# A change to a kernel

A Trainium2 kernel in Tile. Each change is traced through the code before it is run; then its result is given, and at the end why.

## The inputs

From the reference program:

~~~python
D_MODEL = 1024
BATCH = 1
SEQ = 512
DEPTH = 2
N_MIXERS = 2
N_GLA_LAYERS = (DEPTH + 1) // 2
N_ATTN_LAYERS = DEPTH // 2
GRID_W = 64
GLA_HEADS = 4
GLA_KEY_DIM = D_MODEL // 2
GLA_VAL_DIM = D_MODEL
GLA_DK = GLA_KEY_DIM // GLA_HEADS
GLA_DV = GLA_VAL_DIM // GLA_HEADS
GLA_GATE_RANK = 16
GLA_GATE_NORMALIZER = 16.0
GLA_CHUNK = 64
GLA_IN_DIM = 2 * GLA_KEY_DIM + 2 * GLA_VAL_DIM + 2 * GLA_GATE_RANK
ATTN_HEAD_DIM = 128
ATTN_Q_HEADS = D_MODEL // ATTN_HEAD_DIM
ATTN_KV_HEADS = 2
ATTN_GROUP = ATTN_Q_HEADS // ATTN_KV_HEADS
ATTN_QKV_DIM = (ATTN_Q_HEADS + 2 * ATTN_KV_HEADS) * ATTN_HEAD_DIM
QUERY_BLOCK = 128
ROPE_THETA = 10000.0
ROPE_PAIRS_PER_AXIS = ATTN_HEAD_DIM // 4
D_FF = 2816
CONV_WIDTH = 3
NORM_EPS = 1e-6
kernel_name = 'hybrid_gla_gqa2drope_convffn_encoder'
_drawn_inputs = setup_inputs
def setup_inputs(seed: int = 0) -> dict:
    key = jax.random.key(seed)
    ks = jax.random.split(key, 20)
    nrm = lambda k, shape, s: jax.random.normal(k, shape, jnp.float32) * s
    NG, NA = N_GLA_LAYERS, N_ATTN_LAYERS
    return {
        'x': nrm(ks[0], (BATCH, SEQ, D_MODEL), 1.0),
        'norm_mix': 1.0 + nrm(ks[1], (DEPTH, D_MODEL), 0.01),
        'norm_ffn': 1.0 + nrm(ks[2], (DEPTH, D_MODEL), 0.01),
        'gla_w_in': nrm(ks[3], (NG, D_MODEL, GLA_IN_DIM), D_MODEL ** -0.5),
        'gla_w_gate_up_f': nrm(ks[4], (NG, GLA_GATE_RANK, GLA_KEY_DIM), GLA_GATE_RANK ** -0.5),
        'gla_b_gate_f': nrm(ks[5], (NG, GLA_KEY_DIM), 0.1),
        'gla_w_gate_up_b': nrm(ks[6], (NG, GLA_GATE_RANK, GLA_KEY_DIM), GLA_GATE_RANK ** -0.5),
        'gla_b_gate_b': nrm(ks[7], (NG, GLA_KEY_DIM), 0.1),
        'gla_norm': 1.0 + nrm(ks[8], (NG, GLA_DV), 0.01),
        'gla_w_out': nrm(ks[9], (NG, GLA_VAL_DIM, D_MODEL), GLA_VAL_DIM ** -0.5),
        'attn_w_qkv': nrm(ks[10], (NA, D_MODEL, ATTN_QKV_DIM), D_MODEL ** -0.5),
        'attn_q_norm': 1.0 + nrm(ks[11], (NA, ATTN_HEAD_DIM), 0.01),
        'attn_k_norm': 1.0 + nrm(ks[12], (NA, ATTN_HEAD_DIM), 0.01),
        'attn_w_out': nrm(ks[13], (NA, ATTN_Q_HEADS * ATTN_HEAD_DIM, D_MODEL),
                          (ATTN_Q_HEADS * ATTN_HEAD_DIM) ** -0.5),
        'ffn_w_up': nrm(ks[14], (DEPTH, D_MODEL, 2 * D_FF), D_MODEL ** -0.5),
        'ffn_w_conv': nrm(ks[15], (DEPTH, CONV_WIDTH, 2 * D_FF), CONV_WIDTH ** -0.5),
        'ffn_b_conv': nrm(ks[16], (DEPTH, 2 * D_FF), 0.01),
        'ffn_w_down': nrm(ks[17], (DEPTH, D_FF, D_MODEL), D_FF ** -0.5),
    }
def setup_inputs(seed=0):
    import zlib
    import numpy as np
    out = dict(_drawn_inputs(seed))
    spreads = {}
    factors = {'norm_mix': 4.313,
     'norm_ffn': 5.795,
     'gla_b_gate_f': 2.853,
     'gla_b_gate_b': 2.903,
     'gla_norm': 8.0,
     'attn_q_norm': 38.552,
     'attn_k_norm': 45.035,
     'ffn_b_conv': 16.48}
    for name, (base, spread) in spreads.items():
        noise = np.random.default_rng([zlib.crc32(name.encode()), seed]).standard_normal(out[name].shape)
        drawn = base * np.exp(spread * noise) if base else spread * noise
        out[name] = __import__('jax').numpy.asarray(drawn.astype(out[name].dtype))
    for name, factor in factors.items():
        out[name] = (out[name] * factor).astype(out[name].dtype)
    return out
~~~

## The kernel

This version passes the check below. Parts that the changes do not touch are left out, as marked.

~~~python
import collections
from contextlib import ExitStack
import concourse.bass as bass
from concourse import mybir
from concourse._compat import with_exitstack
from concourse.masks import make_identity, make_lower_triangular
F32 = mybir.dt.float32
F32R = mybir.dt.float32r
U8 = mybir.dt.uint8
AF = mybir.ActivationFunctionType
ALU = mybir.AluOpType
P = 128
S = 512
D = 1024
KC = D // P
NT = S // P
EPS = 1e-6
GH, DK, DV = 4, 128, 256
CHUNK = 64
QH, HD = 8, 128
DFF = 2816
FC = DFF // P
SEG_BANKS = (("acc", "acc", "pt", "pt"), ("s", "s", "acc", "acc"), ("acc", "pt", "pt", "s"), ("s", "acc", "acc", "acc"))
GATE_STEPS, GATE_LAG = (0, 2, 5, 7, 10, 12, 15, 17), 2
LAGS = (4, 6)
Q_STEPS = {1: (0, (4,) * 4), 2: (4, (3, 3, 2, 2, 2, 2, 2)), 3: (11, (2,) * 8)}
Q_READY = {1: (4, (3, 3, 2, 1, 1, 0, 1)), 2: (11, (3, 2, 2, 1, 1, 1, 0, 1)), 3: (19, (3, 2, 2, 1, 1, 1, 0, 1))}
O_STEPS = (22, 23, 25, 27, 29, 31, 32, 33, 34, 35, 36, 37)
PC_NORM = 0
PC_BG = PC_NORM + 32
PC_QK = PC_BG + 8
PC_N = PC_QK + 4
@with_exitstack
def hybrid_encoder_kernel(
    ctx: ExitStack,
# ... lines 36 to 42 left out
    scan_mask: bass.AP,
    w_vg: bass.AP,
    w_r: bass.AP,
    w_kq: bass.AP,
# ... lines 47 to 53 left out
):
    nc = tc.nc
    pe, act, dve, pool, sync = nc.tensor, nc.scalar, nc.vector, nc.gpsimd, nc.sync
    mm = pe.matmul
    cp = ctx.enter_context(tc.tile_pool(name="cp", bufs=1))
    sp = ctx.enter_context(tc.tile_pool(name="sp", bufs=1))
    pp = ctx.enter_context(tc.tile_pool(name="pp", bufs=1, space=bass.MemoryType.PSUM))
    uid = [0]
    def nm(s):
        uid[0] += 1
        return f"{s}{uid[0]}"
    PS = {"acc": 3, "s": 2, "pt": 2, "po": 1}
    def bank(tag, n):
        return pp.tile([P, S], F32, tag=tag, bufs=PS[tag], name=nm(n))
    def pair(tag, bufs, dt, n):
        return sp.tile([P, 2 * S], dt, tag=tag, bufs=bufs, name=nm(n))
    def big(dt, n):
        return pair("g", 22, dt, n)
    def tmp(tag, n, w=S):
        return sp.tile([P, w], F32, tag=tag, bufs={"u": 4, "t": 6, "sq": 3}[tag], name=nm(n))
    def tiny(w, n, tag="tiny"):
        return sp.tile([P, 8], F32, tag=tag, bufs={"tiny": 36, "tiny2": 4}[tag], name=nm(n))[:, :w]
    x = [cp.tile([P, S], F32, name=f"x{c}") for c in range(KC)]
    prm = cp.tile([P, PC_N], F32, name="prm")
    class Weights:
        def __init__(self):
            self.todo, self.made, self.raw, self.by_dma, self.pending = [], {}, {}, [], []
        def add(self, src):
            for i in range(src.shape[0]):
                self.todo += [(src, i, 0), (src, i, 1)]
        def make(self, key):
            src, i, h = key
            if h == 0 and (id(src), i) not in self.raw:
                t = sp.tile([P, 4 * S], F32, tag="raw", bufs=2, name=nm("raw"))
                sync.dma_start(t, src[i])
                self.raw[id(src), i] = t
            r = self.raw[id(src), i][:, h * 2 * S : (h + 1) * 2 * S]
            hi, lo = pair("wh", 3, F32R, "wh"), pair("wl", 3, F32R, "wl")
            if any(src is a and i < n for a, n in self.by_dma):
                act.activation(hi, r, AF.Copy)
                act.activation(lo, r, AF.Copy, scale=-1.0)
                self.pending.append((lo, r))
            else:
                self.split(hi, lo, r, 2 if src is w_vg and i < 2 else 1, src is w_vg and i == 0 and h == 0)
            self.made[id(src), i, h] = (hi, lo)
        def flush(self):
            for lo, r in self.pending:
                pool.dma_start(lo.bitcast(F32), r, accum_op=ALU.add)
            self.pending = []
        def split(self, hi, lo, r, pieces, first):
            n = 2 * S // pieces
            for q in range(pieces):
                sl = slice(q * n, (q + 1) * n)
                if first and q == 0:
                    dve.tensor_copy(hi[:, sl], r[:, sl])
                else:
                    act.activation(hi[:, sl], r[:, sl], AF.Copy)
                dve.tensor_tensor(lo[:, sl], r[:, sl], hi[:, sl].bitcast(F32), ALU.subtract)
        def half(self, src, n):
            key = (id(src), n // 2, n % 2)
            self.flush()
            while key not in self.made:
                self.make(self.todo.pop(0))
            if self.todo:
                self.make(self.todo.pop(0))
            return self.made.pop(key)
    W = Weights()
    up = [w_up[i] for i in range(2)]
    down = [w_down[i] for i in range(2)]
    for a in (w_vg, w_kq, w_gout, up[0], down[0]):
        W.add(a)
    qk_order = [w_akq[i : i + 1] for i in range(w_akq.shape[0])]
    for a in qk_order[:2] + [w_av] + qk_order[2:] + [w_aout, up[1], down[1]]:
        W.add(a)
    W.by_dma += [(a, 1) for a in qk_order + [w_av]] + [(w_aout, 2)]
    act.dma_start(prm, par)
    raw = [sp.tile([P, 4 * S], F32, tag="raw", bufs=2, name=f"first{i}") for i in range(2)]
    for c in range(KC):
        sync.dma_start(x[c], xT[c * P : (c + 1) * P, :])
        r = slice((c % 4) * S, (c % 4 + 1) * S)
        sync.dma_start(raw[c // 4][:, r], w_vg[c // 4, :, r])
        W.raw[id(w_vg), c // 4] = raw[c // 4]
    eye = tmp("sq", "eye")[:, :P]
    make_identity(nc, eye)
    identr = cp.tile([P, P], F32R, name="ident")
    dve.tensor_copy(identr, eye)
    ident = identr.bitcast(F32)
    two = tmp("u", "two")
    dve.memset(two[:, :P], 2.0 ** -5)
    dve.memset(two[:, P : 2 * P], -(2.0 ** -6))
    warm = bank("po", "warm")
    for i in range(8):
        mm(warm[:, :P], two[:, :P], two[:, P : 2 * P], start=i == 0, stop=i == 7)
    halfneg = cp.tile([P, 8], F32, name="halfneg")
    dve.tensor_copy(halfneg, warm[:, :8])
    ones = cp.tile([P, 1], F32, name="ones")
    dve.memset(ones, 1.0 / D)
    bd = cp.tile([P, 2], F32, name="bd")
    dve.memset(bd, 0.0)
    dve.memset(bd[0:64, 0:1], 1.0 / HD)
    dve.memset(bd[64:128, 1:2], 1.0 / HD)
    def rsqrt_eps(src, w, n, scale=None, tag="tiny"):
        t = tiny(w, n, tag)
        if scale is None:
            dve.tensor_scalar(t, src, EPS, None, ALU.add)
        else:
            dve.tensor_scalar(t, src, scale, EPS, ALU.mult, ALU.add)
        r = tiny(w, n, tag)
        pool.tensor_tensor(r, t, halfneg[:, :w], ALU.pow)
        return r
    def bcast_rows(cols):
        ps = bank("po", "bc")
        for j in range(NT):
            pe.transpose(ps[:, j * P : (j + 1) * P], cols[j], ident)
        return ps
    class Norm:
        def __init__(self, idx):
            self.idx = idx
            self.ss = None
            self.hl = [None] * KC
            self.done = 0
        def chunk(self, c, late=False):
            self.high(c)
            self.low(c)
            if not late:
                self.square(c)
        def weight(self, c):
            return prm[:, PC_NORM + self.idx * KC + c : PC_NORM + self.idx * KC + c + 1]
        def high(self, c):
            t = pair("xhl", 8, F32R, "xhl")
            act.activation(t[:, :S], x[c], AF.Copy, scale=self.weight(c))
            self.hl[c] = (t[:, :S], t[:, S:])
        def low(self, c):
            hi, lo = self.hl[c]
            dve.scalar_tensor_tensor(lo, x[c], self.weight(c), hi.bitcast(F32), ALU.mult, ALU.subtract)
        def square(self, c):
            q = tmp("sq", "sq")
            act.activation(q, x[c], AF.Square)
            if self.ss is None:
                self.ss = q
            else:
                dve.tensor_tensor(self.ss, self.ss, q, ALU.add)
            self.done += 1
        def tokens(self):
            assert self.done == KC
            ps = bank("po", "ms")
            for j in range(NT):
                mm(ps[:, j : j + 1], self.ss[:, j * P : (j + 1) * P], ones, start=True, stop=True)
            self.ms = ps[:, :NT]
            r = rsqrt_eps(self.ms, NT, "rtok")
            self.rtok = cp.tile([P, NT], F32, name=nm("rtok"))
            dve.tensor_copy(self.rtok, r)
        def rows(self):
            b = bcast_rows([self.rtok[:, j : j + 1].to_broadcast([P, P]) for j in range(NT)])
            self.R = sp.tile([P, S], F32, tag="R", bufs=1, name=nm("R"))
            dve.tensor_copy(self.R, b)
    def mm3(ps, wh, wl, mh, ml, start, stop):
        mm(ps, wh, mh, start=start, stop=False)
        mm(ps, wh, ml, start=False, stop=False)
        mm(ps, wl, mh, start=False, stop=stop)
    def feature_steps(wh, wl, hl, ps):
        for k in range(KC):
            sl = slice(k * P, (k + 1) * P)
            mm3(ps, wh[:, sl], wl[:, sl], *hl[k], k == 0, k == KC - 1)
            if k == 2:
                W.flush()
            yield
    def feature_tile(*a):
        for _ in feature_steps(*a):
            pass
    def token_steps(src, i0, hl, ps, width, per_half):
        for hf in range(KC // per_half):
            wh, wl = W.half(src, i0 + hf)
# ... lines 227 to 239 left out
    def token_tiles(*a):
        for _ in token_steps(*a):
            pass
    def out_steps(src, hl, nxt):
        pss, ws = {}, {}
        def part(ng, ks):
            if ng not in pss:
                pss[ng] = [bank("s" if ng % 2 else "acc", "op") for _ in range(2)]
            for k in ks:
                hf, kk = divmod(k, 4)
                if (ng, hf) not in ws:
                    ws[ng, hf] = W.half(src, ng * 2 + hf)
                wh, wl = ws[ng, hf]
                for i, (wt, mv) in enumerate(((wh, hl[k][0]), (wh, hl[k][1]), (wl, hl[k][0]))):
                    for n in range(2):
                        sl = slice((kk * 2 + n) * P, (kk * 2 + n + 1) * P)
                        mm(pss[ng][n], wt[:, sl], mv, start=k == 0 and i == 0, stop=k == KC - 1 and i == 2)
                W.flush()
                yield
        def end(ng):
            for n in range(2):
                c = ng * 2 + n
                dve.tensor_tensor(x[c], x[c], pss[ng][n], ALU.add)
                nxt.chunk(c)
        yield from part(0, range(6))
        yield from part(1, range(6))
        for ng in range(2):
            yield from part(ng, (6, 7))
            end(ng)
        for ng in (2, 3):
            yield from part(ng, range(KC))
            end(ng)
    def gla(norm, nxt):
# ... lines 273 to 281 left out
        g = [big(F32, "g") for _ in range(NT)]
        def seg(i, between=None):
            ps = [bank(tag, "vg") for tag in SEG_BANKS[i]]
            for n, _ in enumerate(token_steps(w_vg, i * 4, norm.hl, ps, S, 2)):
                if between is not None:
                    between(n)
            return ps
        def seg_out(ps, dst, h):
            for j in range(NT):
                o = dst[j][:, h * S : (h + 1) * S]
                r = norm.rtok[:, j : j + 1]
                dve.tensor_scalar(o, ps[j], r, None, ALU.mult)
        ps = seg(0)
# ... lines 295 to 300 left out
        smask = cp.tile([P, P], U8, name="smask")
# ... lines 302 to 304 left out
        cw = cp.tile([P, 2 * 2 * FC * 4], F32, name="cw")
        rraw = sp.tile([P, KC * 32], F32, tag="sq", bufs=3, name="rraw")
# ... lines 307 to 309 left out
        rw4 = rw.rearrange("p (k o c) -> p k o c", k=KC, o=4)
        act.activation(rw4[:, :, 0:3, :], rv.to_broadcast([P, KC, 3, 32]), AF.Copy)
        dve.tensor_tensor(rw4[:, :, 3:4, :], rv, rw4[:, :, 0:1, :].bitcast(F32), ALU.subtract)
        graw = sp.tile([P, 4 * S], F32, tag="raw", bufs=2, name="graw")
        for i in range(4):
            sync.dma_start(graw[i * 32 : (i + 1) * 32, : 2 * S], w_gate)
        gst = big(F32R, "gst")
        act.activation(gst, graw[:, : 2 * S], AF.Copy)
        pool.tensor_tensor(gst[64:96, :], graw[64:96, : 2 * S], gst[64:96, :].bitcast(F32), ALU.subtract)
        rp = bank("acc", "rp")
        for k in range(KC):
            for i in range(2):
                mm(rp, rw[:, k * P : (k + 1) * P], norm.hl[k][i], start=k == 0 and i == 0, stop=k == KC - 1 and i == 1)
        norm.rows()
        rf = tmp("u", "rf")
        dve.tensor_tensor(rf, rp, norm.R, ALU.mult)
        rst = sp.tile([P, S], F32R, tag="u", bufs=4, name="rst")
        act.activation(rst, rf, AF.Copy)
        dve.tensor_tensor(rst[32:64, :], rf[32:64, :], rst[32:64, :].bitcast(F32), ALU.subtract)
        EK, FK = {}, {}
        act.preload_act_table_set("natural_log_exp_and_others")
        def gate(n):
            h, d = divmod(n, 2)
            z = bank("po", "z")
            col = (d * GH + h) * P
            mm(z, gst[:, col : col + P], rst, start=True, stop=True)
            b = prm[:, PC_BG + d * GH + h : PC_BG + d * GH + h + 1]
            a = tmp("u", "ga")
            act.activation(a, z, AF.Abs, bias=b)
            m = tmp("u", "gm")
            dve.tensor_scalar(m, z, b, 0.0, ALU.add, ALU.min)
            act.activation(a, a, AF.Exp, scale=-1.0)
            act.activation(a, a, AF.Ln, bias=1.0)
            pool.tensor_tensor(m, m, a, ALU.subtract)
# ... lines 344 to 364 left out
        gates = [gate(n) for n in range(2 * GH)]
        def beside(n):
            for lag in (GATE_LAG, 0):
                if n - lag in GATE_STEPS:
                    next(gates[GATE_STEPS.index(n - lag)], None)
# ... lines 370 to 412 left out
            def upper():
                dve.copy_predicated(at3, msk, banks[1].rearrange("p (s c) -> p s c", c=P))
# ... lines 415 to 460 left out
        def tail(h):
            for c in (2 * h, 2 * h + 1):
                tp = bank("pt", "tp")
                for s in range(NT):
                    pe.transpose(tp[:, s * P : (s + 1) * P], g[s][:, c * P : (c + 1) * P], ident)
                t = pair("xhl", 8, F32R, "oT")
                act.activation(t[:, :S], tp, AF.Copy)
                dve.tensor_tensor(t[:, S:], tp, t[:, :S].bitcast(F32), ALU.subtract)
                oh[c] = (t[:, :S], t[:, S:])
        kqt = proj(0)
        for j in range(NT):
            act.activation(g[j], g[j], AF.Silu)
            pool.tensor_tensor(g[j].rearrange("p (h c) -> p h c", c=DV), g[j].rearrange("p (h c) -> p h c", c=DV),
                               gnw.rearrange("p (o c) -> p o c", o=1).to_broadcast([P, GH, DV]), ALU.mult)
        for h in range(GH):
            nxtk = proj(h + 1) if h + 1 < GH else None
            core(h, kqt, (lambda: tail(h - 1)) if h else None)
            kqt = nxtk
        sync.dma_start(cw, conv)
        osteps = out_steps(w_gout, oh, nxt)
        for _ in range(12):
            next(osteps)
        tail(GH - 1)
        for _ in osteps:
            pass
        return cw
    def ffn(layer, norm, cw, nxt):
        hl = []
        for m in range(FC):
            res, pss = [], []
            for t in range(2):
                ps = bank("s" if t else "acc", "up")
                feature_tile(*W.half(up[layer], 2 * m + t), norm.hl, ps)
                pss.append(ps)
                if m == 0 and t == 0:
                    norm.tokens()
                elif m == 0:
                    norm.rows()
            for t in range(2):
                ps = pss[t]
                cc = ((layer * 2 + t) * FC + m) * 4
                w = lambda i: cw[:, cc + i : cc + i + 1]
                u = tmp("u", "u")
                dve.tensor_tensor(u, ps, norm.R, ALU.mult)
                y = tmp("t", "y")
                act.activation(y, u, AF.Identity, scale=w(1), bias=w(3))
                dve.scalar_tensor_tensor(y[:, 1:], u[:, : S - 1], w(0), y[:, 1:], ALU.mult, ALU.add)
                dve.scalar_tensor_tensor(y[:, : S - 1], u[:, 1:], w(2), y[:, : S - 1], ALU.mult, ALU.add)
                res.append(y)
            act.activation(res[1], res[1], AF.Silu)
            dve.tensor_tensor(res[0], res[0], res[1], ALU.mult)
            t = big(F32R, "gu")
            act.activation(t[:, :S], res[0], AF.Copy)
            dve.tensor_tensor(t[:, S:], res[0], t[:, :S].bitcast(F32), ALU.subtract)
            hl.append((t[:, :S], t[:, S:]))
        cur, last = None, []
        for c in range(KC):
            ps = bank("acc", "dn")
            for k in range(FC):
                u = c * FC + k
                if u % 8 == 0:
                    cur = W.half(down[layer], u // 8)
                sl = slice((u % 8) * P, (u % 8 + 1) * P)
                if nxt is None and c == KC - 1 and k >= FC - 2:
                    last.append((cur[0][:, sl], cur[1][:, sl], *hl[k]))
                    continue
                mm3(ps, cur[0][:, sl], cur[1][:, sl], *hl[k], k == 0, k == FC - 1)
            for cols in (slice(0, S // 2), slice(S // 2, S)):
                for i, (wh, wl, mh, ml) in enumerate(last):
                    mm3(ps[:, cols], wh, wl, mh[:, cols], ml[:, cols], False, cols.stop == S and i == len(last) - 1)
            if nxt is not None or c < KC - 1:
                dve.tensor_tensor(x[c], x[c], ps, ALU.add)
                if nxt is not None:
                    nxt.chunk(c)
                else:
                    sync.dma_start(out[c * P : (c + 1) * P, :], x[c])
            else:
                for sl, queue in ((slice(0, S // 2), sync), (slice(S // 2, S), act)):
                    dve.tensor_tensor(x[c][:, sl], x[c][:, sl], ps[:, sl], ALU.add)
                    queue.dma_start(out[c * P : (c + 1) * P, sl], x[c][:, sl])
    def attention(norm, nxt):
        act.preload_act_table_set("natural_log_exp_and_others")
        cs = big(F32, "rope")
        sync.dma_start(cs, rope)
        cos, sin = cs[:, :S], cs[:, S:]
        eps = cp.tile([P, 2 * NT], F32, name="eps")
        eps = {1.0: eps[:, :NT], float(HD): eps[:, NT:]}
        by_block = lambda a: a.rearrange("p (j o) -> p j o", o=1).to_broadcast([P, NT, 2])
        by_two = lambda a: a.rearrange("p (j e) -> p j e", e=2)
        def scale_tok(sq, by, keep):
            ps = bank("pt", "hs")
            for j in range(NT):
                mm(ps[:, 2 * j : 2 * j + 2], sq[:, j * P : (j + 1) * P], bd, start=True, stop=True)
            t = tiny(8, "hs", "tiny2")
            dve.scalar_tensor_tensor(by_two(t), by_two(ps[:, :8]), by, by_block(eps[by]), ALU.mult, ALU.add)
            o = cp.tile([P, 8], F32, name=nm(keep))
            pool.tensor_tensor(o, t, halfneg, ALU.pow)
            return o
        def roped(i, wcol, by, keep, tag="acc"):
# ... lines 560 to 570 left out
            def turned(n):
                dst, src, w, tab = rt[n]
                dve.scalar_tensor_tensor(dst, src, w, tab, ALU.mult, ALU.mult)
# ... lines 574 to 587 left out
            def head(e):
                r = slice(64 * e, 64 * e + 64)
                sub.tensor_tensor(res[e][0:64, :], t[0][r, :], t[1][r, :], ALU.subtract)
                pool.tensor_tensor(res[e][64:128, :], t[2][r, :], t[3][r, :], ALU.add)
                return res[e]
            return head, sc
        def split(y, tile_):
            act.activation(tile_[:, :S], y, AF.Copy)
            dve.tensor_tensor(tile_[:, S:], y, tile_[:, :S].bitcast(F32), ALU.subtract)
        def whole(gen):
            while True:
                try:
                    next(gen)
                except StopIteration as e:
                    return e.value
# ... lines 603 to 616 left out
        def qpair(i, tag="acc"):
            head, sc = yield from roped(1 + i, PC_QK, float(HD), "qsc", tag)
            for e in range(2):
                y = head(e)
                yield
                t = big(F32R, "q")
                split(y, t)
                heads[2 * i + e] = (t, sc, e)
                yield
        def run(gen, n):
            for _ in range(n):
                next(gen)
# ... lines 629 to 638 left out
        kk = whole(kg)
        run(qg, 2)
        ps = [bank("acc" if j < 2 else "pt", "av") for j in range(NT)]
# ... lines 642 to 656 left out
        def scores(h, j):
            qt, sc, e = heads[h]
            kt = kk[h // 4]
            js = slice(j * P, (j + 1) * P)
            s = bank("s", "s")
            mm3(s, qt[:, js], qt[:, S + j * P : S + (j + 1) * P], kt[:, :S], kt[:, S:], True, True)
            scj = sc[:, 2 * j + e : 2 * j + e + 1]
            mx, nb, sm, rc = (tiny(1, n) for n in ("mx", "nb", "sm", "rc"))
            dve.reduce_max(mx, s, axis=mybir.AxisListType.X)
            dve.tensor_scalar(nb, mx, scj, -1.0, ALU.mult, ALU.mult)
            p = tmp("t", "p")
            act.activation(p, s, AF.Exp, scale=scj, bias=nb, accum_out=sm)
            probs[h, j] = (p, sm, rc)
        def shares(h, j):
            p, sm, rc = probs[h, j]
            dve.reciprocal(rc, sm)
            dve.tensor_scalar(p, p, rc, None, ALU.mult)
            probs[h, j] = p
        def copy(h, j):
            t = sp.tile([P, S], F32R, tag="t", bufs=6, name=nm("pr"))
            act.dma_start(t.bitcast(F32), probs[h, j])
            probs[h, j] = t
        def turn(h, j):
            hf, i = divmod(j, 2)
            if i == 0:
                pts[h, hf] = tuple(big(F32R, n).rearrange("p (k q) -> p k q", q=256) for n in ("pth", "ptl"))
            ph3, pl3 = pts[h, hf]
            p = probs.pop((h, j))
            tp = bank("pt", "pt")
            for k in range(NT):
                pe.transpose(tp[:, k * P : (k + 1) * P].bitcast(F32R), p[:, k * P : (k + 1) * P], identr)
            isl = slice(i * P, (i + 1) * P)
            tp3 = tp.rearrange("p (k q) -> p k q", q=P)
            act.activation(ph3[:, :, isl], tp3, AF.Copy)
            dve.tensor_tensor(pl3[:, :, isl], tp3, ph3[:, :, isl].bitcast(F32), ALU.subtract)
        def mix(h, hf):
            ph3, pl3 = pts.pop((h, hf))
            vo = (h // 4) * HD
            if hf == 0:
                pos[h] = bank("po", "po")
            dst = pos[h][:, hf * 256 : (hf + 1) * 256]
            for k in range(NT):
                vsl = slice(k * 256 + vo, k * 256 + vo + HD)
                mm3(dst, vh[:, vsl], vl[:, vsl], ph3[:, k, :], pl3[:, k, :], k == 0, k == NT - 1)
            if hf == 1:
                t = big(F32R, "oT") if h < 4 else pair("xhl", 8, F32R, "oT")
                split(pos[h], t)
                oh[h] = (t[:, :S], t[:, S:])
# ... lines 705 to 715 left out
        for t in range(len(blocks) + LAG2):
            if t < len(blocks):
                scores(*blocks[t])
            if 1 <= t <= len(blocks):
                copy(*blocks[t - 1])
            for g in plan[t]:
                next(g, None)
            if LAG <= t < len(blocks) + LAG:
                turn(*blocks[t - LAG])
            if t < len(blocks):
                shares(*blocks[t])
            if t >= LAG2:
                h, j = blocks[t - LAG2]
                if j % 2 == 1:
                    mix(h, j // 2)
        whole(osteps)
    norms = [Norm(i) for i in range(4)]
    cw = gla(norms[0], norms[1])
    ffn(0, norms[1], cw, norms[2])
    attention(norms[2], norms[3])
    ffn(1, norms[3], cw, None)
def _layout(inputs):
    import numpy as np
    i = {k: np.asarray(v) for k, v in inputs.items()}
    con = np.ascontiguousarray
    a = {}
    a["xT"] = con(i["x"][0].T)
    fm = lambda w: w.reshape(-1, P).T
    q, k = i["attn_q_norm"][0], i["attn_k_norm"][0]
    dup = lambda w: np.concatenate([w, w])[:, None]
    a["par"] = con(np.concatenate(
        [fm(i["norm_mix"][0]), fm(i["norm_ffn"][0]), fm(i["norm_mix"][1]), fm(i["norm_ffn"][1]),
         fm(i["gla_b_gate_f"][0]), fm(i["gla_b_gate_b"][0]),
         dup(q[:64]), dup(q[64:]), dup(k[:64]), dup(k[64:])], axis=1))
    cv = np.concatenate([i["ffn_w_conv"], i["ffn_b_conv"][:, None, :]], axis=1)
    a["conv"] = con(cv.reshape(2, 4, 2 * FC, P).transpose(3, 0, 2, 1).reshape(P, -1))
    a["gla_norm"] = con(np.broadcast_to(i["gla_norm"][0], (P, DV)))
    wg = np.zeros((32, 1024), np.float32)
    wg[:16, :512] = i["gla_w_gate_up_f"][0]
    wg[16:, 512:] = i["gla_w_gate_up_b"][0]
    a["w_gate"] = wg
    inv = (10000.0 ** (-np.arange(32) / 32)).astype(np.float32)
    row = np.repeat(np.arange(8, dtype=np.float32), 64)
    col = np.tile(np.arange(64, dtype=np.float32), 8)
    ang = np.concatenate([row[:, None] * inv, col[:, None] * inv], axis=1).T.astype(np.float64)
    ang = np.concatenate([ang, ang])
    a["rope"] = con(np.concatenate([np.cos(ang), np.sin(ang)], axis=1).astype(np.float32))
    sm = np.ones((P, S + 1), np.float32)
    sm[:, ::CHUNK] = 0.0
    a["scan_mask"] = sm
    w = i["gla_w_in"][0]
    ks = lambda m: m.reshape(m.shape[0] // P, P, -1)
    vg = ks(w[:, 1024:3072]).reshape(2, 4, P, 4, S)
    a["w_vg"] = con(vg.transpose(3, 0, 2, 1, 4).reshape(8, P, 4 * S))
    a["w_r"] = con(ks(w[:, 3072:]).transpose(1, 0, 2).reshape(P, KC * 32))
    qk = ks(w[:, :1024]).reshape(KC, P, 2, GH, P)[:, :, ::-1]
    a["w_kq"] = con(qk.transpose(3, 1, 2, 0, 4).reshape(GH, P, 4 * S))
    def outw(m):
        return con(ks(m).reshape(KC, P, 4, 2, P).transpose(2, 1, 0, 3, 4).reshape(4, P, 4 * S))
    a["w_gout"] = outw(i["gla_w_out"][0])
    w = i["attn_w_qkv"][0]
    def halves(m):
        n = m.shape[1] // 256
        t = m.reshape(KC, P, n, 2, 2, 64)
        return t.transpose(2, 1, 4, 0, 3, 5).reshape(n, P, 4 * S)
    a["w_akq"] = con(np.concatenate([halves(w[:, 1024:1280]), halves(w[:, :1024])]))
    a["w_av"] = con(ks(w[:, 1280:]).transpose(1, 0, 2).reshape(1, P, 4 * S))
    a["w_aout"] = outw(i["attn_w_out"][0])
    up = i["ffn_w_up"].reshape(2, KC, P, 2, FC, P)
    a["w_up"] = con(up.transpose(0, 4, 2, 3, 1, 5).reshape(2, FC, P, 4 * S))
    dn = i["ffn_w_down"].reshape(2, FC, P, KC, P)
    dn = dn.transpose(0, 3, 1, 2, 4).reshape(2, KC * FC // 16, 16, P, P)
    a["w_down"] = con(dn.transpose(0, 1, 3, 2, 4).reshape(2, -1, P, 4 * S))
    return a
def kernel(**inputs):
    import numpy as _np
    import concourse.bacc as _bacc
    import concourse.tile as _tile
    from concourse import mybir as _mybir
    from concourse.bass_utils import run_bass_kernel_spmd as _run
    nc = _bacc.Bacc("TRN2", target_bir_lowering=False, num_devices=1)
    arrays, args = {}, {}
    for name, a in _layout(inputs).items():
        arrays[f"in_{name}_dram"] = a
        args[name] = nc.dram_tensor(f"in_{name}_dram", a.shape, _mybir.dt.from_np(a.dtype), kind="ExternalInput").ap()
    args["out"] = nc.dram_tensor("out_0_dram", (D, S), _mybir.dt.from_np(_np.dtype("float32")), kind="ExternalOutput").ap()
    with _tile.TileContext(nc) as tc:
        hybrid_encoder_kernel(tc, **args)
    r = _run(nc, [arrays], core_ids=[0])
    return _np.ascontiguousarray(r.results[0]["out_0_dram"].T)[None]
~~~

## The check

Each version is built for the chip and then run in the instruction-level simulator with its race detector on. The run must end, and the outputs must be finite and agree with the reference within bounds. A version can fail by a data race, a semaphore race, a deadlock, NaN or inf, wrong values, a read of memory that it has not written, or a refusal by the build. The simulator fills memory that was never written with NaN and refuses most reads of bytes that still belong to an earlier tile. Tile gives a tile its slot at its first write; tiles of one tag take their slots in the order in which the code first writes them, while other ready work may be reordered; a deadlock over slots is found when the kernel is built. The race detector takes semaphore waits and drains, with what follows from them, as order. Queue order serves between TensorE's matmuls and transposes, except in the row-tile case below; on another engine it does not order a compute instruction's write after an earlier compute instruction's read, whatever the distance. It also counts as data races, when nothing orders them, two engines on one PSUM bank and 32-partition quadrant, reads included; two matmuls from different row tiles of one tiling mode into one bank and quadrant; and two Pool instructions in which different Q7 cores both read or both write the same 16 partitions, the cores being counted from each operand's start partition. A wait on an engine's compute instruction covers its earlier compute instructions. Most reads of SBUF or PSUM bytes last written under another tensor's name are refused, padding included.

## Change 1, to the kernel above

~~~diff
--- before.py
+++ after.py
@@ -1,4 +1,5 @@
 import collections
+import contextlib
 from contextlib import ExitStack
 import concourse.bass as bass
 from concourse import mybir
@@ -26,6 +27,10 @@
 Q_STEPS = {1: (0, (4,) * 4), 2: (4, (3, 3, 2, 2, 2, 2, 2)), 3: (11, (2,) * 8)}
 Q_READY = {1: (4, (3, 3, 2, 1, 1, 0, 1)), 2: (11, (3, 2, 2, 1, 1, 1, 0, 1)), 3: (19, (3, 2, 2, 1, 1, 1, 0, 1))}
 O_STEPS = (22, 23, 25, 27, 29, 31, 32, 33, 34, 35, 36, 37)
+PLAIN = 4
+PARTS = (4, 4, 4, 4, 3, 3)
+TILES = {4: (2, 2, 2, 2), 3: (3, 3, 2)}
+AHEAD = 4
 PC_NORM = 0
 PC_BG = PC_NORM + 32
 PC_QK = PC_BG + 8
@@ -69,36 +74,88 @@
         return sp.tile([P, 2 * S], dt, tag=tag, bufs=bufs, name=nm(n))
     def big(dt, n):
         return pair("g", 22, dt, n)
-    def tmp(tag, n, w=S):
-        return sp.tile([P, w], F32, tag=tag, bufs={"u": 4, "t": 6, "sq": 3}[tag], name=nm(n))
+    stage = []
+    def tmp(tag, n, w=S, dt=F32):
+        pool_ = sp if tag == "sq" else stage[-1]
+        return pool_.tile([P, w], dt, tag=tag, bufs={"u": 4, "t": 6, "sq": 3}[tag], name=nm(n))
     def tiny(w, n, tag="tiny"):
         return sp.tile([P, 8], F32, tag=tag, bufs={"tiny": 36, "tiny2": 4}[tag], name=nm(n))[:, :w]
     x = [cp.tile([P, S], F32, name=f"x{c}") for c in range(KC)]
     prm = cp.tile([P, PC_N], F32, name="prm")
     class Weights:
         def __init__(self):
-            self.todo, self.made, self.raw, self.by_dma, self.pending = [], {}, {}, [], []
+            self.todo, self.made, self.raw, self.sums, self.by_dma, self.pending = [], {}, {}, {}, [], []
+            self.ahead = 1
         def add(self, src):
             for i in range(src.shape[0]):
                 self.todo += [(src, i, 0), (src, i, 1)]
         def make(self, key):
+            print("MK", uid[0], (key[0] if isinstance(key[0],str) else next((n for n,a in (("up0",up[0]),("up1",up[1]),("d0",down[0]),("d1",down[1]),("aout",w_aout),("vg",w_vg),("gout",w_gout),("av",w_av)) if a is key[0]),"qk"),)+key[1:])
+            if isinstance(key[0], str):
+                getattr(self, key[0])(key)
+                return
             src, i, h = key
+            alone = any(src is a for a in down)
+            if alone:
+                first = src is down[0] and False
+                t = pair("xhl", 8, F32, "draw") if (i, h) != (0, 0) else big(F32, "draw")
+                sync.dma_start(t, src[i][:, h * 2 * S : (h + 1) * 2 * S])
+                self.convert(key, t, (i, h) == (0, 0), True)
+                return
             if h == 0 and (id(src), i) not in self.raw:
                 t = sp.tile([P, 4 * S], F32, tag="raw", bufs=2, name=nm("raw"))
                 sync.dma_start(t, src[i])
                 self.raw[id(src), i] = t
             r = self.raw[id(src), i][:, h * 2 * S : (h + 1) * 2 * S]
-            hi, lo = pair("wh", 3, F32R, "wh"), pair("wl", 3, F32R, "wl")
             if any(src is a and i < n for a, n in self.by_dma):
-                act.activation(hi, r, AF.Copy)
+                self.convert(key, r, False, True)
+            else:
+                hi, lo = pair("wh", 3, F32R, "wh"), pair("wl", 3, F32R, "wl")
+                self.split(hi, lo, r, 2 if src is w_vg and i < 2 else 1, src is w_vg and i == 0 and h == 0)
+                self.made[id(src), i, h] = (hi, lo)
+        def convert(self, key, r, spare, by_dma):
+            n = r.shape[1]
+            if spare:
+                hi, lo = (pair("xhl", 8, F32R, n_)[:, :n] for n_ in ("xwh", "xwl"))
+            else:
+                hi, lo = pair("wh", 3, F32R, "wh")[:, :n], pair("wl", 3, F32R, "wl")[:, :n]
+            act.activation(hi, r, AF.Copy)
+            if by_dma:
                 act.activation(lo, r, AF.Copy, scale=-1.0)
-                self.pending.append((lo, r))
+                self.pending.append((lo.bitcast(F32), r))
             else:
-                self.split(hi, lo, r, 2 if src is w_vg and i < 2 else 1, src is w_vg and i == 0 and h == 0)
-            self.made[id(src), i, h] = (hi, lo)
+                dve.tensor_tensor(lo, r, hi.bitcast(F32), ALU.subtract)
+            self.made[(id(key[0]),) + key[1:] if not isinstance(key[0], str) else key] = (hi, lo)
+        def load(self, key):
+            _, layer, m = key
+            src = up[layer][m]
+            r = sp.tile([P, 4 * S], F32, tag="raw", bufs=2, name=nm("raw"))
+            e = big(F32, "sum") if m <= PLAIN + 1 else pair("xhl", 8, F32, "sum")
+            sync.dma_start(r, src)
+            sync.dma_start(e[:, :S], src[:, 2 * S : 3 * S])
+            self.pending.append((e[:, :S], src[:, 3 * S :]))
+            self.pending.append((r[:, 2 * S : 3 * S], src[:, :S]))
+            self.raw[layer, m], self.sums[layer, m] = r, e
+        def rowA1(self, key):
+            _, layer, m = key
+            self.convert(key, self.raw[layer, m][:, : 2 * S], m > PLAIN, False)
+        def sum12(self, key):
+            _, layer, m = key
+            r, e = self.raw[layer, m], self.sums[layer, m]
+            dve.tensor_tensor(e[:, S:], e[:, :S], r[:, :S], ALU.add)
+            self.convert(key, e, m > PLAIN, False)
+        def sum43(self, key):
+            _, layer, m = key
+            r, e = self.raw[layer, m], self.sums[layer, m]
+            dve.tensor_tensor(r[:, S : 2 * S], r[:, S : 2 * S], e[:, S:], ALU.add)
+            self.convert(key, r[:, S : 3 * S], False, False)
+        def oneA22(self, key):
+            _, layer, m = key
+            self.convert(key, self.raw.pop((layer, m))[:, 3 * S :], m == PLAIN, False)
+            del self.sums[layer, m]
         def flush(self):
-            for lo, r in self.pending:
-                pool.dma_start(lo.bitcast(F32), r, accum_op=ALU.add)
+            for dst, src in self.pending:
+                pool.dma_start(dst, src, accum_op=ALU.add)
             self.pending = []
         def split(self, hi, lo, r, pieces, first):
             n = 2 * S // pieces
@@ -110,22 +167,51 @@
                     act.activation(hi[:, sl], r[:, sl], AF.Copy)
                 dve.tensor_tensor(lo[:, sl], r[:, sl], hi[:, sl].bitcast(F32), ALU.subtract)
         def half(self, src, n):
-            key = (id(src), n // 2, n % 2)
+            return self.get((id(src), n // 2, n % 2))
+        def get(self, key):
             self.flush()
             while key not in self.made:
                 self.make(self.todo.pop(0))
-            if self.todo:
-                self.make(self.todo.pop(0))
+            for _ in range(self.ahead):
+                if self.todo:
+                    self.make(self.todo.pop(0))
             return self.made.pop(key)
     W = Weights()
     up = [w_up[i] for i in range(2)]
     down = [w_down[i] for i in range(2)]
-    for a in (w_vg, w_kq, w_gout, up[0], down[0]):
+    def part_tiles(p):
+        first = KC * sum(PARTS[:p])
+        return [(c, range(first + c * PARTS[p], first + (c + 1) * PARTS[p])) for c in range(KC)]
+    def part_keys(layer, tiles):
+        return [(down[layer], u // 16, u // 8 % 2) for _, us in tiles for u in us if u % 8 == 0]
+    def schedule():
+        beside, m = {}, 0
+        for p, n in enumerate(PARTS):
+            tiles = part_tiles(p - 1) if p else []
+            for share in TILES[n]:
+                beside[m], tiles, m = tiles[:share], tiles[share:], m + 1
+        return beside
+    BESIDE = schedule()
+    def add_ffn(layer):
+        for m in range(PLAIN):
+            if m == PLAIN - 1:
+                W.todo.append(("load", layer, PLAIN))
+            W.todo += [(up[layer], m, 0), (up[layer], m, 1)]
+        for m in range(PLAIN, FC):
+            if m + 1 < FC:
+                W.todo.append(("load", layer, m + 1))
+            W.todo += [(n, layer, m) for n in ("rowA1", "sum12", "sum43")]
+            W.todo += part_keys(layer, BESIDE[m])
+            W.todo.append(("oneA22", layer, m))
+        W.todo += part_keys(layer, part_tiles(len(PARTS) - 1))
+    for a in (w_vg, w_kq, w_gout):
         W.add(a)
+    add_ffn(0)
     qk_order = [w_akq[i : i + 1] for i in range(w_akq.shape[0])]
-    for a in qk_order[:2] + [w_av] + qk_order[2:] + [w_aout, up[1], down[1]]:
+    for a in qk_order[:2] + [w_av] + qk_order[2:] + [w_aout]:
         W.add(a)
-    W.by_dma += [(a, 1) for a in qk_order + [w_av]] + [(w_aout, 2)]
+    add_ffn(1)
+    W.by_dma += [(a, 1) for a in qk_order + [w_av]] + [(w_aout, 2)] + [(a, PLAIN) for a in up]
     act.dma_start(prm, par)
     raw = [sp.tile([P, 4 * S], F32, tag="raw", bufs=2, name=f"first{i}") for i in range(2)]
     for c in range(KC):
@@ -138,7 +224,7 @@
     identr = cp.tile([P, P], F32R, name="ident")
     dve.tensor_copy(identr, eye)
     ident = identr.bitcast(F32)
-    two = tmp("u", "two")
+    two = tmp("sq", "two")
     dve.memset(two[:, :P], 2.0 ** -5)
     dve.memset(two[:, P : 2 * P], -(2.0 ** -6))
     warm = bank("po", "warm")
@@ -323,7 +409,7 @@
         norm.rows()
         rf = tmp("u", "rf")
         dve.tensor_tensor(rf, rp, norm.R, ALU.mult)
-        rst = sp.tile([P, S], F32R, tag="u", bufs=4, name="rst")
+        rst = tmp("u", "rst", dt=F32R)
         act.activation(rst, rf, AF.Copy)
         dve.tensor_tensor(rst[32:64, :], rf[32:64, :], rst[32:64, :].bitcast(F32), ALU.subtract)
         EK, FK = {}, {}
@@ -477,6 +563,10 @@
             core(h, kqt, (lambda: tail(h - 1)) if h else None)
             kqt = nxtk
         sync.dma_start(cw, conv)
+        taps = cw.rearrange("p (l t m w) -> p l t m w", l=2, t=2, m=FC)
+        for l in range(2):
+            v_ = taps[:, l, 1, PLAIN:, 0:3]
+            dve.tensor_scalar(v_, v_, -1.0, None, ALU.mult)
         osteps = out_steps(w_gout, oh, nxt)
         for _ in range(12):
             next(osteps)
@@ -485,59 +575,167 @@
             pass
         return cw
     def ffn(layer, norm, cw, nxt):
-        hl = []
-        for m in range(FC):
-            res, pss = [], []
+        H = S // 2
+        wide = lambda n: stage[-1].tile([P, 2 * S], F32, tag="w4", bufs=4, name=nm(n))
+        hl, forms = [], {}
+        def build():
+            hs = []
+            for i in range(4):
+                t = big(F32, "h")
+                for e in range(2):
+                    c = 2 * i + e
+                    dve.scalar_tensor_tensor(t[:, e * S : (e + 1) * S], x[c], norm.weight(c), norm.R,
+                                             ALU.mult, ALU.mult)
+                    yield
+                hs.append(t.rearrange("p (c s) -> p c s", s=S))
+            q2 = (slice(0, 2), slice(2, 4))
+            blk = lambda i, j: [hs[2 * i + q][:, :, j * H : (j + 1) * H] for q in range(2)]
+            b11, b12, b21, b22 = blk(0, 0), blk(0, 1), blk(1, 0), blk(1, 1)
+            v4 = lambda t: t.rearrange("p (k s) -> p k s", s=H)
+            def pieces(name, srcs):
+                hi, lo = v4(big(F32R, "th")), v4(big(F32R, "tl"))
+                n = 4 // len(srcs)
+                for q, src in enumerate(srcs):
+                    sl = slice(q * n, (q + 1) * n)
+                    act.activation(hi[:, sl], src, AF.Copy)
+                    dve.tensor_tensor(lo[:, sl], src, hi[:, sl].bitcast(F32), ALU.subtract)
+                forms[name] = (hi, lo)
+            def combine(eng, dst, a, b, op):
+                for q in range(2):
+                    eng.tensor_tensor(dst[:, q2[q]], a[q], b[q], op)
+            halves = lambda t: [t[:, q] for q in q2]
+            pieces("B11", b11)
+            yield
+            t1, t2, t3 = (v4(big(F32, "ts")) for _ in range(3))
+            combine(dve, t1, b11, b12, ALU.subtract)
+            yield
+            combine(dve, t2, b22, halves(t1), ALU.add)
+            yield
+            pieces("T2", [t2])
+            yield
+            pieces("T1", [t1])
+            yield
+            combine(pool, t3, b22, b12, ALU.subtract)
+            combine(pool, t2, halves(t2), b21, ALU.subtract)
+            yield
+            pieces("B21", b21)
+            yield
+            pieces("B22", b22)
+            yield
+            pieces("T3", [t3])
+            yield
+            pieces("T4", [t2])
+            yield
+        building = build()
+        def gated(m, u):
+            y = wide("y")
+            for t in range(2):
+                cc = ((layer * 2 + t) * FC + m) * 4
+                w = lambda i: cw[:, cc + i : cc + i + 1]
+                ut, yt = u[:, t * S : (t + 1) * S], y[:, t * S : (t + 1) * S]
+                act.activation(yt, ut, AF.Identity, scale=w(1), bias=w(3))
+                dve.scalar_tensor_tensor(yt[:, 1:], ut[:, : S - 1], w(0), yt[:, 1:], ALU.mult, ALU.add)
+                dve.scalar_tensor_tensor(yt[:, : S - 1], ut[:, 1:], w(2), yt[:, : S - 1], ALU.mult, ALU.add)
+            act.activation(y[:, S:], y[:, S:], AF.Silu)
+            dve.tensor_tensor(y[:, :S], y[:, :S], y[:, S:], ALU.mult)
+            t = big(F32R, "gu")
+            act.activation(t[:, :S], y[:, :S], AF.Copy)
+            dve.tensor_tensor(t[:, S:], y[:, :S], t[:, :S].bitcast(F32), ALU.subtract)
+            hl.append((t[:, :S], t[:, S:]))
+        def plain(m):
+            u = wide("u")
             for t in range(2):
                 ps = bank("s" if t else "acc", "up")
                 feature_tile(*W.half(up[layer], 2 * m + t), norm.hl, ps)
-                pss.append(ps)
                 if m == 0 and t == 0:
                     norm.tokens()
                 elif m == 0:
                     norm.rows()
-            for t in range(2):
-                ps = pss[t]
-                cc = ((layer * 2 + t) * FC + m) * 4
-                w = lambda i: cw[:, cc + i : cc + i + 1]
-                u = tmp("u", "u")
-                dve.tensor_tensor(u, ps, norm.R, ALU.mult)
-                y = tmp("t", "y")
-                act.activation(y, u, AF.Identity, scale=w(1), bias=w(3))
-                dve.scalar_tensor_tensor(y[:, 1:], u[:, : S - 1], w(0), y[:, 1:], ALU.mult, ALU.add)
-                dve.scalar_tensor_tensor(y[:, : S - 1], u[:, 1:], w(2), y[:, : S - 1], ALU.mult, ALU.add)
-                res.append(y)
-            act.activation(res[1], res[1], AF.Silu)
-            dve.tensor_tensor(res[0], res[0], res[1], ALU.mult)
-            t = big(F32R, "gu")
-            act.activation(t[:, :S], res[0], AF.Copy)
-            dve.tensor_tensor(t[:, S:], res[0], t[:, :S].bitcast(F32), ALU.subtract)
-            hl.append((t[:, :S], t[:, S:]))
-        cur, last = None, []
-        for c in range(KC):
+                else:
+                    for _ in range(4 if m < PLAIN - 1 else 8):
+                        next(building, None)
+                if m == 0 and t == 1:
+                    dve.tensor_tensor(u[:, :S], first, norm.R, ALU.mult)
+                    dve.tensor_tensor(u[:, S:], ps, norm.R, ALU.mult)
+                elif m > 0:
+                    dve.tensor_tensor(u[:, t * S : (t + 1) * S], ps, norm.R, ALU.mult)
+                first = ps
+            gated(m, u)
+        def product(dst, pair_, at, form, start, stop):
+            hi, lo = forms[form]
+            for kk in range(4):
+                sl = slice((at + kk) * P, (at + kk + 1) * P)
+                for i, (w, b) in enumerate(((pair_[0], hi), (pair_[0], lo), (pair_[1], hi))):
+                    mm(dst, w[:, sl], b[:, kk], start=start and kk == 0 and i == 0,
+                       stop=stop and kk == 3 and i == 2, skip_group_check=True)
+        cur = [None]
+        def down_tile(p, c, us, last):
             ps = bank("acc", "dn")
-            for k in range(FC):
-                u = c * FC + k
+            k0 = sum(PARTS[:p])
+            late = []
+            for i, u in enumerate(us):
                 if u % 8 == 0:
-                    cur = W.half(down[layer], u // 8)
+                    cur[0] = W.half(down[layer], u // 8)
                 sl = slice((u % 8) * P, (u % 8 + 1) * P)
-                if nxt is None and c == KC - 1 and k >= FC - 2:
-                    last.append((cur[0][:, sl], cur[1][:, sl], *hl[k]))
+                if last and nxt is None and c == KC - 1 and i >= len(us) - 2:
+                    late.append((cur[0][0][:, sl], cur[0][1][:, sl], *hl[k0 + i]))
                     continue
-                mm3(ps, cur[0][:, sl], cur[1][:, sl], *hl[k], k == 0, k == FC - 1)
-            for cols in (slice(0, S // 2), slice(S // 2, S)):
-                for i, (wh, wl, mh, ml) in enumerate(last):
-                    mm3(ps[:, cols], wh, wl, mh[:, cols], ml[:, cols], False, cols.stop == S and i == len(last) - 1)
-            if nxt is not None or c < KC - 1:
-                dve.tensor_tensor(x[c], x[c], ps, ALU.add)
-                if nxt is not None:
-                    nxt.chunk(c)
-                else:
-                    sync.dma_start(out[c * P : (c + 1) * P, :], x[c])
-            else:
-                for sl, queue in ((slice(0, S // 2), sync), (slice(S // 2, S), act)):
+                mm3(ps, cur[0][0][:, sl], cur[0][1][:, sl], *hl[k0 + i], i == 0, i == len(us) - 1)
+            for cols in (slice(0, H), slice(H, S)):
+                for i, (wh, wl, mh, ml) in enumerate(late):
+                    mm3(ps[:, cols], wh, wl, mh[:, cols], ml[:, cols], False, cols.stop == S and i == len(late) - 1)
+            if late:
+                for sl, queue in ((slice(0, H), sync), (slice(H, S), act)):
                     dve.tensor_tensor(x[c][:, sl], x[c][:, sl], ps[:, sl], ALU.add)
                     queue.dma_start(out[c * P : (c + 1) * P, sl], x[c][:, sl])
+                return
+            dve.tensor_tensor(x[c], x[c], ps, ALU.add)
+            if last and nxt is not None:
+                nxt.chunk(c)
+            elif last:
+                sync.dma_start(out[c * P : (c + 1) * P, :], x[c])
+        def seven(m, part):
+            X = bank("s", "X")
+            a1 = W.get(("rowA1", layer, m))
+            product(X[:, :H], a1, 0, "B11", True, False)
+            s12 = W.get(("sum12", layer, m))
+            product(X[:, H:], s12, 4, "T2", False, True)
+            v = stage[-1].tile([P, H], F32, tag="v", bufs=2, name=nm("v"))
+            act.activation(v, X[:, :H], AF.Copy)
+            dve.tensor_tensor(v, v, X[:, H:], ALU.subtract)
+            Y = bank("pt", "Y")
+            product(Y[:, :H], s12, 0, "T1", True, False)
+            s43 = W.get(("sum43", layer, m))
+            product(Y[:, H:], s43, 4, "T3", False, False)
+            u = wide("u")
+            dve.tensor_tensor(u[:, 3 * H :], v, Y[:, :H], ALU.add)
+            dve.tensor_tensor(u[:, 3 * H :], u[:, 3 * H :], Y[:, H:], ALU.add)
+            for c, us in BESIDE[m]:
+                down_tile(part - 1, c, us, False)
+            product(X[:, :H], a1, 4, "B21", False, True)
+            act.activation(u[:, :H], X[:, :H], AF.Copy)
+            a22 = W.get(("oneA22", layer, m))
+            product(Y[:, H:], a22, 0, "T4", False, True)
+            product(Y[:, :H], s43, 0, "B22", False, True)
+            dve.tensor_tensor(u[:, H : 3 * H].rearrange("p (t s) -> p t s", s=H),
+                              v.rearrange("p (t s) -> p t s", t=1).to_broadcast([P, 2, H]),
+                              Y.rearrange("p (t s) -> p t s", s=H), ALU.add)
+            gated(m, u)
+        m = 0
+        for part, n in enumerate(PARTS):
+            for _ in range(n):
+                if m < PLAIN:
+                    plain(m)
+                    if m == PLAIN - 1:
+                        for _ in building:
+                            pass
+                        W.ahead = AHEAD
+                else:
+                    seven(m, part)
+                m += 1
+        W.ahead = 1
+        for c, us in part_tiles(len(PARTS) - 1):
+            down_tile(len(PARTS) - 1, c, us, True)
     def attention(norm, nxt):
         act.preload_act_table_set("natural_log_exp_and_others")
         cs = big(F32, "rope")
@@ -673,7 +871,7 @@
             dve.tensor_scalar(p, p, rc, None, ALU.mult)
             probs[h, j] = p
         def copy(h, j):
-            t = sp.tile([P, S], F32R, tag="t", bufs=6, name=nm("pr"))
+            t = tmp("t", "pr", dt=F32R)
             act.dma_start(t.bitcast(F32), probs[h, j])
             probs[h, j] = t
         def turn(h, j):
@@ -730,10 +928,20 @@
                     mix(h, j // 2)
         whole(osteps)
     norms = [Norm(i) for i in range(4)]
-    cw = gla(norms[0], norms[1])
-    ffn(0, norms[1], cw, norms[2])
-    attention(norms[2], norms[3])
-    ffn(1, norms[3], cw, None)
+    @contextlib.contextmanager
+    def staged(name):
+        with tc.tile_pool(name=name, bufs=1) as p:
+            stage.append(p)
+            yield
+            stage.pop()
+    with staged("gla"):
+        cw = gla(norms[0], norms[1])
+    with staged("ffn0"):
+        ffn(0, norms[1], cw, norms[2])
+    with staged("att"):
+        attention(norms[2], norms[3])
+    with staged("ffn1"):
+        ffn(1, norms[3], cw, None)
 def _layout(inputs):
     import numpy as np
     i = {k: np.asarray(v) for k, v in inputs.items()}
~~~

### Trace

1. The diff, in order.
- Constants: `PLAIN = 4`, `PARTS`, `TILES`, `AHEAD = 4`.
- `tmp`: tags "u" and "t" move into per-stage pools; "sq" stays in `sp`.
- `Weights`: `make` gains a `print`, dispatch on string keys and the `alone` branch. New are `convert`, `load`, `rowA1`, `sum12`, `sum43`, `oneA22` and `get`, which makes `self.ahead` items per call. Tags: raw (2), wh/wl (3 each), xhl (8), g (22).
- `add_ffn`, `part_tiles` and `BESIDE` order the weight stream; `by_dma` gains `(a, PLAIN) for a in up`.
- `two` moves to "sq"; `rst` goes through `tmp`.
- `gla`: taps of `cw` are negated for m >= 4.
- `ffn`: a seven-product form with `w4` (4), `v` (2), banks X ("s") and Y ("pt"), and down projection in parts.
- `copy` uses `tmp`; stages are wrapped in pools.

2. Stage pools. Each `stage[-1]` read happens inside a `staged` block, and `two`, formerly "u", is now "sq", so no lookup hits an empty list. An ffn stage holds `w4` 4 × 4 KiB plus `v` 2 × 1 KiB = 18 KiB, against 8 + 12 = 20 KiB for u and t. Space does not grow.

3. PSUM in `seven`. Do the two groups in one bank destroy each other? X[:, :H] starts with B11 and start=True. X[:, H:] comes with start=False, and by the Trainium skill's PSUM rules its clear bits make it overwrite. B21 then adds to the left half without a new start. Y does the same with T1, T3, T4, B22. The groups use disjoint columns, so the sums stand.

4. Deferred sums. Does `sum12` read `e[:, :S]` before the accumulate in `pending` is issued? The stream holds load m+1, then A1, s12, s43, down keys and A22 of m, then load m+2, A1 of m+1 and s12 of m+1. At least seven items separate a load from its `sum12`, each `get` flushes first, and at most four ahead items are made per call. A flush falls between them.

5. Is a by-DMA half ever returned unflushed? `get` flushes only at its start, so a key made in its own `while` is returned with lo = -r. The stream is `(2,0) (2,1) load4 (3,0) (3,1) load5`. If the lead is one item at ffn entry, half(4) makes (2,1), half(5) makes load4, and half(6) finds (3,0) missing. It is then made in the `while`, as `up[0]` with i = 3 < PLAIN goes through `convert` with by_dma. `feature_steps` runs `mm3` for k = 0, 1, 2 and only then `if k == 2: W.flush()`. Those three chunks would use lo = -r, which nearly cancels the hi term. The lead of one follows from sequential gets in `gla`; `proj` is partly left out, so the lead is not certain. This would be wrong values at run time.

6. How far ahead does the stream run after `W.ahead = AHEAD`? The lines are `for _ in range(self.ahead): if self.todo: self.make(self.todo.pop(0))`. Each `get` pops four items and consumes one, so this is no fixed distance; the lead grows by about three per call.
- seven(4): gets rowA1, sum12, sum43, one down half (u = 0), oneA22. One item comes from the `while`, plus 5 × 4 = 20, so 21 items.
- Left of ffn 0 at that point: loads 6..21 = 16, four kinds × 18 = 72, down keys 176 / 8 = 22; total 110. About 20 go per m, so they end near seven(9).
- Then `todo` continues with w_akq (2 + 8 halves), w_av (2), w_aout (8) = 20. Near seven(10) and seven(11) come `up[1]`, load4 and load5 of layer 1, and layer 1's own stream of 110.
- The 18 sevens pop roughly 340 to 360 items; everything left is about 110 + 20 + 10 + 110 = 250. The whole weight stream, layer 1 included, is made inside ffn 0's loop.

7. What does that do to slots? Tiles of one tag get their slots in the order of their first writes in code.
- xhl has 8 slots. Layer 1 puts into it: down key (0,0) hi and lo (`spare` True), A22 of m = 4 (2), sum6 (1), A1 of m = 5 (2), s12 of m = 5 (2), then draws and more. That is over 8 tiles by its second seven.
- Apart from sum6 and the draws, their readers are layer 1's `seven(4)` and later products, which need `forms` or `hl`, built from `x` after attention.
- Attention reads `norms[2].hl`, made by `nxt.chunk(c)` in the last part of ffn 0: `t = pair("xhl", 8, F32R, "xhl")`. Those first writes follow in code after all the layer 1 xhl tiles.

8. Could the early tiles drain before attention? Down key (0,0) of layer 1 is read only by layer 1's `down_tile`, whose moving operand `hl[0..3]` comes from layer 1's `plain`. `plain` needs `norms[3].hl`, hence attention's output. So the cycle is: `norms[2].high(0)` waits behind layer 1's xhl tiles; those wait to be read by ffn 1; ffn 1 waits on attention; attention waits on `norms[2].high`. Reordering other ready work does not help, because every edge is a data dependency or the within-tag order.

9. Is there relief if layer 1's conversions never get that far? wh also has 3 slots, and 10 + 2 + 8 + 8 = 28 attention and plain-up tiles come before layer 1's first later wh tile. They drain only through attention. If layer 1's xhl writes stall behind those, `norms[2].high` still stands after them in its tag. The cycle closes either way.

10. Tag g in ffn 0 alone: 14 form tiles plus at most 8 "gu" tiles reach 22, once the early sums and the draw are freed. That fits ffn 0's own needs. Layer 1's two sums and draw, written meanwhile, add pressure, but the xhl cycle does not need them.

11. Ranking. The slot cycle through xhl holds for every schedule; it is met while the kernel is built. The unflushed half of step 5 would be met only in a run, and partly depends on unseen lines. The forecast is a deadlock over slots, caused by `get` making four items per call without bounding the lead. The `print` in `make` is only tracing; the version computes the full result by intent.

Verdict before the run: it deadlocks (chance of passing: 3 in 100).

### Result

The version deadlocked.

~~~text
DeadlockException: Deadlock detected!
Tile wh696_3552 (needed by I-3554, InstActivation from kernel.py::122) is waiting for a slot of tag 'wh' of pool 'sp' (bufs=3); all of that tag's slots are held by wh687_3518, wh689_3522, wh692_3528.
Tile wl697_3553 (needed by I-3555, InstActivation from kernel.py::124) is waiting for a slot of tag 'wl' of pool 'sp' (bufs=3); all of that tag's slots are held by wl688_3519, wl690_3523, wl693_3529.
Tile raw703_3566 (needed by I-3567, InstDMACopy from kernel.py::107) is waiting for a slot of tag 'raw' of pool 'sp' (bufs=2); all of that tag's slots are held by raw691_3526, raw698_3556.
If the tiles on a line above must be live at the same time, raise bufs= for their tag or give some of them another tag.
  line 1010, in kernel: with _tile.TileContext(nc) as tc:
~~~

## Trying a fix

Steps 6 and 9 found it: `get` consumes one item but makes four, so attention halves fill wh. Likely wh687, wh689 and wh692 are such halves, and wh696 waits. The repair holds the lead at one, since wh has 3 slots, and skips loads, mending step 5 too.

~~~diff
--- before.py
+++ after.py
@@ -31,5 +31,5 @@
 PARTS = (4, 4, 4, 4, 3, 3)
 TILES = {4: (2, 2, 2, 2), 3: (3, 3, 2)}
-AHEAD = 4
+AHEAD = 1
 PC_NORM = 0
 PC_BG = PC_NORM + 32
@@ -174,4 +174,6 @@
                 self.make(self.todo.pop(0))
             for _ in range(self.ahead):
+                while self.todo and isinstance(self.todo[0][0], str) and self.todo[0][0] == "load":
+                    self.make(self.todo.pop(0))
                 if self.todo:
                     self.make(self.todo.pop(0))
~~~

Each `get` now consumes one converted item and makes one. In `seven`, wh peaks at 3, for example with sum43, a down half and A22, or at m = 16 with sum43 and two down halves. By the same count raw stays at 2, xhl within 8 and g near 21 of 22. Each DMA half meets a flush before use. The tight wh count and the untested seven-product arithmetic remain as risks, yet a pass is likely. Chance of passing: 77 in 100.

The patched version gave wrong values.

~~~text
output 0 (1, 512, 1024): relative error 1.137e+00 (under 2e-2 is asked for); farthest at (0, 30, 176): -128.60220336914062 for 99.98716735839844
~~~

### A second try, on top of the first

The first fault is gone: the build ends and the kernel runs, so the lead of one cured the slots. The relative error of 1.137e+00 shows a second fault that it hid. `_layout` still packs `w_down` with unit u = c * FC + k, c outermost over all 22 k. The change reads it by parts: `part_tiles` starts part p at `KC * sum(PARTS[:p])`, and `down_tile` pairs unit u with `hl[k0 + i]`. For part 0 and c = 1, it reads u = 4, which holds the block c = 0, k = 4, and multiplies it by `hl[0]`. The new `down_tile` order set this off in both layers. A repair can pack the units as p, then c, then k within the part. Doing it in `_layout` keeps every load contiguous and the slot order unchanged.

~~~diff
--- before.py
+++ after.py
@@ -995,5 +995,8 @@
     a["w_up"] = con(up.transpose(0, 4, 2, 3, 1, 5).reshape(2, FC, P, 4 * S))
     dn = i["ffn_w_down"].reshape(2, FC, P, KC, P)
-    dn = dn.transpose(0, 3, 1, 2, 4).reshape(2, KC * FC // 16, 16, P, P)
+    dn = dn.transpose(0, 3, 1, 2, 4)
+    dn = np.concatenate([dn[:, :, sum(PARTS[:p]) : sum(PARTS[: p + 1])].reshape(2, -1, P, P)
+                         for p in range(len(PARTS))], axis=1)
+    dn = dn.reshape(2, KC * FC // 16, 16, P, P)
     a["w_down"] = con(dn.transpose(0, 1, 3, 2, 4).reshape(2, -1, P, 4 * S))
     return a
~~~

Unit `KC * sum(PARTS[:p]) + c * PARTS[p] + i` now holds block (c, k0 + i), as `down_tile` expects, and the 176 units still fill 22 rows. No instruction, slot or space total changes. Recounting the seven products, with the second rows and the taps of t = 1 both negated, gives the four wanted blocks. What remains is the chance of another value fault that this one covers. Chance of passing: 91 in 100.

The patched version passed the check.

The run confirms both repairs together: the weight stream fits its slots, and the regrouped `w_down` gives values within bounds. The two patched versions differ only in the packing of `w_down`, so that hunk mended the values. `AHEAD = 1` and the load skip were only run together: the need for the skip rests on step 5, and nothing was run on a chip. The second try's "the 176 units still fill 22 rows" is false as a count for one layer: its 176 units fill 11 rows of 16 units, which are 22 halves of 8; 22 rows is the count for both layers. The patch cures both faults. It gives up the lead of four, as `AHEAD` is now 1; the tracing `print` in `make` could also go.

## Why change 1 failed

Two rules decide the case. The check says that tiles of one tag are first written in code order and that a deadlock over slots is found at build. Before the change `half` made one item and returned one, so the lead stayed fixed; the new `get` makes four and returns one.

The second rule is that the packing of the units in `_layout` and their numbering in the code that reads them must be the same. The old down loop read `u = c * FC + k`, as `_layout` packs it. The change numbered units by parts and left the packing alone. Every index stayed in range and every byte was written, so only the comparison with the reference could find it.

On a chip. The build stops while the instructions are being ordered, so no program exists and nothing reaches a chip.

The trace in hindsight. The forecast was right; step 6 decided it, with the lead growing about three per call. The message names wh, wl and raw, so the xhl cycle of steps 7 and 8 is not shown; step 9 foresaw a stall at wh.

Step 6's "The 18 sevens pop roughly 340 to 360 items" is false: the stream holds only the roughly 250 that the step itself counts, so the pops stop there. Step 11's "the version computes the full result by intent" overlooks the order of `w_down`: with the deadlock gone, the values were wrong, and the patched version passed once the packing followed the parts.

Step 4's "At least seven items separate a load from its `sum12`" fails for load 4 of each layer: only `(3,0)`, `(3,1)`, load 5 and `rowA1` stand between. It fails for load 21 too, with six items between. In layer 0 `ahead` is still 1 at load 4, so a flush still falls between.

Step 5 leaned partly on `proj`, partly left out. Its doubt was never run alone: the deadlock came first, and the patched version already skipped loads when it first ran.

To carry over. When a prefetch loop makes several items per request, check that the number outstanding is bounded, and compare it with the slots of each tag. When a loop order over stored weights changes, check the host layout too.
